# A change to a kernel

A Trainium2 kernel in raw Bass. Each change is traced through the code before it is run; then its result is given, and at the end why.

## The inputs

From the reference program:

~~~python
D_MODEL = 1024
BATCH = 1
SEQ = 512
DEPTH = 4
N_MIXERS = 3
EPS = 1e-6
D_FF = -(-8 * D_MODEL // (3 * 256)) * 256
FOURIER_GROUP = 128
N_FOURIER_GROUPS = D_MODEL // FOURIER_GROUP
S5_GROUP = 16
S5_GROUPS = D_MODEL // S5_GROUP
S5_STATE = 64
S5_DT_MIN = 1e-3
S5_DT_MAX = 1e-1
HEAD_DIM = 64
HEADS_PER_GROUP = D_MODEL // HEAD_DIM
DILATED_GROUPS = ((128, 1), (512, 4), (2048, 16))
N_ATTN_GROUPS = len(DILATED_GROUPS)
N_ATTN_HEADS = N_ATTN_GROUPS * HEADS_PER_GROUP
QKV_WIDTH = N_ATTN_GROUPS * 3 * HEADS_PER_GROUP * HEAD_DIM
ATTN_OUT = HEADS_PER_GROUP * HEAD_DIM
NUM_BUCKETS = 32
MAX_DISTANCE = 1024
N_LAYERS_A = (DEPTH + 2) // 3
N_LAYERS_B = (DEPTH + 1) // 3
N_LAYERS_C = DEPTH // 3
DEPTH_2 = 1
D_MIX = D_MODEL
D_GROUP = D_MIX // 4
N_HEADS = D_GROUP // HEAD_DIM
Q_BLOCK = 128
RWKV_LORA = 32
CONV_WIDTH = 4
LRU_C = 8.0
RMS_EPS = 1e-6
GN_EPS = 64e-5
N_RWKV_SHIFT = 3 * D_GROUP + 2 * RWKV_LORA
N_IN = 14 * D_GROUP + N_HEADS + 2 * RWKV_LORA
def setup_inputs(seed=0):
    out = dict(first_inputs(seed))
    for name, value in second_inputs(seed + 1).items():
        if name != "x":
            out[name + "_2"] = value
    return out
def setup_inputs(seed=0):
    import zlib
    import numpy as np
    out = dict(_drawn_inputs(seed))
    spreads = {}
    factors = {'s5_lambda_re': 64.0,
     'attn_q_gain': 6.541,
     'attn_k_gain': 6.848,
     'b_forget_2': 39.56,
     'rwkv_w2_2': 8.0,
     'rwkv_a0_2': 8.0,
     'rwkv_a2_2': 8.0,
     'rwkv_k_k_2': 8.0,
     'rwkv_k_a_2': 6.366,
     'rwkv_ln_g_2': 7.051,
     'rwkv_ln_b_2': 27.792,
     'lru_conv_b_2': 4.42,
     'lru_b_a_2': 64.0,
     'lru_b_x_2': 64.0}
    for name, (base, spread) in spreads.items():
        noise = np.random.default_rng([zlib.crc32(name.encode()), seed]).standard_normal(out[name].shape)
        drawn = base * np.exp(spread * noise) if base else spread * noise
        out[name] = jnp.asarray(drawn.astype(out[name].dtype))
    for name, factor in factors.items():
        out[name] = (out[name] * factor).astype(out[name].dtype)
    return out
~~~

## The kernel

This version passes the check below. Parts that the changes do not touch are left out, as marked.

~~~python
from contextlib import ExitStack
import numpy as np
import concourse.bass as bass
from concourse import mybir
F32 = mybir.dt.float32
R32 = mybir.dt.float32r
ALU = mybir.AluOpType
ACT = mybir.ActivationFunctionType
AX = mybir.AxisListType.X
RAWS = 2
SLOTS = 3
UT = 16
class Counts:
    def __init__(self):
        self.of, self.known = {}, False
# ... lines 16 to 18 left out
        self.of[key] = (sem, n)
    def at(self, *key):
        return self.of[key] if self.known else (None, 0)
class Nothing:
    def then_inc(self, sem, n):
        return self
class Engine:
# ... lines 26 to 32 left out
    def up(self, *key):
        self.n += 1
        if key:
            self.counts.put(key, self.sem, self.n)
        return self.sem, 1
    def mark(self, *key):
        self.counts.put(key, self.sem, self.n)
    def now(self):
        return self.sem, self.n
    def wait_ge(self, sem, n):
        if self.e is not None and n and n > self.seen.get(sem.name, 0):
            self.seen[sem.name] = n
            self.e.wait_ge(sem, n)
# ... lines 46 to 48 left out
    def bg(self):
        for g in list(self.bgs):
            if next(g, self) is self:
                self.bgs.remove(g)
    def tiles(self, n):
        for _ in range(n):
            yield self.unit, self.place
            self.place += 1
            if self.place == UT:
                self.unit, self.place = self.unit + 1, 0
# ... lines 59 to 61 left out
    def mm(self, out, lhsT, rhs, start, stop):
        if self.e is None:
            return Nothing()
        return self.e.matmul(out, lhsT, rhs, start=start, stop=stop, skip_group_check=True)
    def tr(self, out, a, ident):
        if self.e is None:
            return Nothing()
        return self.e.transpose(out, a, ident)
# ... lines 70 to 73 left out
    def act(self, out, a, f, scale=1.0, bias=0.0, accum=None):
        self.room()
        if f in (ACT.Exp, ACT.Ln):
            self.explogs()
        elif f not in (ACT.Copy, ACT.Identity, ACT.Abs, ACT.Square):
            self.explog = False
        if self.e is None:
            return Nothing()
        if accum is not None:
            return self.e.activation(out, a, f, bias=bias, scale=scale, accum_out=accum)
        return self.e.activation(out, a, f, bias=bias, scale=scale)
    def tt(self, out, a, b, op):
        self.room()
        return Nothing() if self.e is None else self.e.tensor_tensor(out, a, b, op)
    def ts(self, out, a, s1, s2, op0, op1=None):
        self.room()
        if self.e is None:
            return Nothing()
        if op1 is None:
            return self.e.tensor_scalar(out, a, s1, None, op0)
        return self.e.tensor_scalar(out, a, s1, s2, op0, op1)
    def stt(self, out, a, s, b, op0, op1):
        self.room()
        if self.e is None:
            return Nothing()
        return self.e.scalar_tensor_tensor(out=out, in0=a, scalar=s, in1=b, op0=op0, op1=op1)
    def cp(self, out, a):
        self.room()
        return Nothing() if self.e is None else self.e.tensor_copy(out, a)
    def red(self, out, a, op):
        self.room()
        return Nothing() if self.e is None else self.e.tensor_reduce(out, a, AX, op)
    def scan(self, out, a, b, init, op0, op1):
        self.room()
        return Nothing() if self.e is None else self.e.tensor_tensor_scan(out, a, b, init, op0, op1)
    def recip(self, out, a):
        self.room()
        return Nothing() if self.e is None else self.e.reciprocal(out, a)
# ... lines 112 to 119 left out
    def up(self, *key):
        self.n += 16
        if key:
            self.counts.put(key, self.sem, self.n)
        return self.sem, 16
class Ring:
    def __init__(self, banks):
        self.banks, self.of, self.was = banks, {}, {}
        self.start()
    def start(self):
        self.n, self.old, self.held = 0, [None] * len(self.banks), {}
    def take(self, *key, hold=False):
        while self.n % len(self.banks) in self.held.values():
            self.n += 1
        i = self.n % len(self.banks)
        self.n += 1
        self.of[key], self.was[key], self.old[i] = self.banks[i], self.old[i], key
        if hold:
            self.held[key] = i
        return self.banks[i]
    def let(self, *key):
        del self.held[key]
    def __getitem__(self, key):
        return self.of.get(key, self.banks[0])
class Kernel:
# ... lines 145 to 147 left out
        self.at = self.counts.at
    def sb(self, ctx, name, shape, dt=F32):
        return ctx.enter_context(self.nc.sbuf_tensor(f"{name}_", shape, dt))
# ... lines 151 to 160 left out
    def after(self, pe, ring, *key):
        old = ring.was[key]
        return self.at("out", *old) if old else (None, 0)
# ... lines 164 to 171 left out
def load(K, sp, upto):
    while sp.staged <= min(upto, sp.upto):
        u = sp.staged
        if u >= RAWS:
            sp.wait_ge(*K.at("lo", u - RAWS))
        sp.dma(K.raw[u % RAWS][:, :], K.units[u]).then_inc(*K.lane(f"raw{u % RAWS}").up("raw", u))
        sp.staged += 1
def high(K, ac, upto):
    while ac.staged <= min(upto, ac.upto):
        u = ac.staged
        ac.wait_ge(*K.at("raw", u))
        if u >= SLOTS:
            ac.wait_ge(*K.at("used", u - SLOTS))
        ac.act(K.wh[K.slot[u]][:, :], K.raw[u % RAWS][:, :], ACT.Copy).then_inc(*ac.up("hi", u))
        ac.staged += 1
def low(K, dv, upto):
    while dv.staged <= min(upto, dv.upto):
# ... lines 189 to 191 left out
        dv.tt(K.wl[t][:, :], K.raw[u % RAWS][:, :], K.wh[t][:, :].bitcast(F32), ALU.subtract).then_inc(*dv.up("lo", u))
        dv.staged += 1
def loads(K, sp, n):
    for u, j in sp.tiles(n):
        if j == 0:
            load(K, sp, u + 3)
def highs(K, ac, n):
    for u, j in ac.tiles(n):
        if j == 0:
            high(K, ac, u + 2)
def lows(K, dv, n):
# ... lines 203 to 214 stand in the diff
        pe.mm(out, h, rh, k == 0, False)
        pe.mm(out, h, rl, False, False)
        if j == UT - 1:
            pe.mm(out, l, rh, False, k == n - 1).then_inc(*pe.up("used", u))
        elif k == n - 1:
# ... lines 220 to 225 stand in the diff
        if s:
            ac.wait_ge(*K.at("rsum", s - 1))
        ac.act(K.ssq[:, :], K.x[:, 0, :], ACT.Square).then_inc(*ac.up("ss", s, 0))
    else:
        if m > 2:
            ac.wait_ge(*K.at("ss", s, m - 2))
        ac.act(K.sq[m % 2][:, :], K.x[:, m, :], ACT.Square).then_inc(*ac.up("sqr", s, m))
def square_vector(K, dv, s, m):
    if m:
        dv.wait_ge(*K.at("sqr", s, m))
        dv.wait_ge(*K.at("ss", s, m - 1))
        dv.tt(K.ssq[:, :], K.ssq[:, :], K.sq[m % 2][:, :], ALU.add).then_inc(*dv.up("ss", s, m))
# ... lines 238 to 269 left out
def project_tensor(K, pe, s, rhs, first=0, bg=True):
# ... lines 271 to 466 left out
        pe.mm(o, lh, rh, n in (0, 4), False)
# ... lines 468 to 487 left out
def feat_scalar(K, ac, s, gr):
    for hf in range(2):
        b, ph, _ = feat_views(K, s, gr, hf)
# ... lines 491 to 625 left out
    P, d = K.prep, K.d
# ... lines 627 to 632 left out
    for _ in range(PREP_FIRST):
# ... lines 634 to 673 left out
    P = K.prep
# ... lines 675 to 683 left out
    ac.act(u[5], u[1], ACT.Sin, scale=0.5).then_inc(*ac.up("p.s2"))
    for _ in range(PREP_FIRST - 2):
        yield
    for pc in range(16):
        for _ in range(6):
# ... lines 689 to 706 left out
    P = K.prep
# ... lines 708 to 759 left out
    for _ in range(7):
# ... lines 761 to 768 left out
    for _ in range(4):
# ... lines 770 to 816 left out
    P = K.prep
    pw = P.pw
    yield
    for _ in range(6):
# ... lines 821 to 828 left out
    for _ in range(9):
# ... lines 830 to 835 left out
    for _ in range(4):
# ... lines 837 to 848 left out
        for _ in range(8):
# ... lines 850 to 852 left out
    P = K.prep
    ce, wn = P.ce, P.wn
    for _ in range(PREP_FIRST):
        yield
    for pc in range(16):
        for _ in range(6):
# ... lines 859 to 969 left out
        bg = K.gb.take("gt", m)
# ... lines 971 to 1062 left out
def s5_vector(K, dv, g, nxt):
    Z = K.s5
    H, s1 = Z.H, Z.s1
    at = [1, 1]
# ... lines 1067 to 1082 left out
    def step_both():
        far = 128 * (at[0] - at[1]) - 64
        now = bass.AP(H, 128 * at[1] + 64, [[8192, 128], [far, 2], [1, 64]])
        old = bass.AP(H, 128 * at[1] - 64, [[8192, 128], [0, 2], [far, 2], [1, 64]])
# ... lines 1087 to 1103 left out
    dv.deep = 0
# ... lines 1105 to 1107 left out
    for _ in range(LEAD):
# ... lines 1109 to 1133 left out
    dv.deep = 2
# ... lines 1135 to 1174 left out
    sp.upto = len(K.units) - 1
# ... lines 1176 to 1201 left out
    B, d = K.bias, K.d
# ... lines 1203 to 1206 left out
    B = K.bias
# ... lines 1208 to 1213 left out
    B = K.bias
# ... lines 1215 to 1219 left out
    B, d = K.bias, K.d
# ... lines 1221 to 1258 left out
def spans(g):
    if g == 0:
        cuts = [(0, 64), (64, 128), (192, 128), (320, 128), (448, 64)]
# ... lines 1262 to 1300 left out
        for j, (_, n) in enumerate(spans(g)):
# ... lines 1302 to 1309 left out
        for j, (_, n) in enumerate(spans(g)):
# ... lines 1311 to 1351 left out
def scores_vector(K, dv, g, c):
    A = K.att
    i = c % 2
    P, nmx = A.Pm[i], A.nmx
# ... lines 1356 to 1363 left out
    for h in range(2):
        hd = 2 * c + h
        for b0, blocks in enumerate(score_parts(g)):
            b = K.mb["S", g, c, h, b0]
            dv.wait_ge(*K.at("S", g, c, h, b0))
            if blocks == (0, 3):
                dv.tt(P[:, h, 0, 64:256], b[:, 64:256], A.bias[:, hd, 64:256], ALU.add).then_inc(*dv.up())
                first = dv.now()
# ... lines 1372 to 1388 left out
def scores_scalar(K, ac, g, c):
# ... lines 1390 to 1392 left out
    for h in range(2):
        hd = 2 * c + h
# ... lines 1395 to 1400 left out
def products_tensor(K, pe, g, c):
    A = K.att
    i = c % 2
    O = K.gb.take("O", g, c)
    pe.wait_ge(*K.after(pe, K.gb, "O", g, c))
    todo = turned_parts(g)
    def weigh(n):
# ... lines 1408 to 1410 left out
        hd = 2 * c + h
        for y, (x, c0, nk, vt) in enumerate(sub):
# ... lines 1413 to 1423 left out
        for y, (x, c0, nk, _) in enumerate(sub):
# ... lines 1425 to 1715 left out
def take(K, pe, ring, *key, hold=False):
    b = ring.take(*key, hold=hold)
    pe.wait_ge(*K.after(pe, ring, *key))
    pe.rows.pop(id(b), None)
    return b
def pmm(pe, b, row, out, lhsT, rhs, start, stop):
    old, done = pe.rows.get(id(b), (row, None))
    if old != row:
        pe.wait_ge(*done)
    pe.mm(out, lhsT, rhs, start, stop).then_inc(*pe.up())
    pe.rows[id(b)] = (row, pe.now())
# ... lines 1727 to 1734 left out
    for turn in range(2):
# ... lines 1736 to 1747 left out
def proj_tensor(K, pe, *key, hold=False):
    b = K.gb.take(*key, hold=True)
    pe.wait_ge(*K.after(pe, K.gb, *key))
    gemm(K, pe, b, lambda k: (K.hh[:, k, :], K.hl[:, k, :], ("h", 8, k)), 8, (4,))
    pe.mark(*key)
    pe.rows.pop(id(b), None)
    if not hold:
        K.gb.let(*key)
def proj_scalar(K, ac):
    highs(K, ac, 4)
    ac.bg()
    highs(K, ac, 4)
def proj_vector(K, dv):
    lows(K, dv, 4)
    dv.bg()
    lows(K, dv, 4)
def proj_gpsimd(po):
    po.bg()
def proj_sync(K, sp):
# ... lines 1767 to 1776 left out
    X = K.mx
# ... lines 1778 to 1875 left out
    X = K.mx
# ... lines 1877 to 1904 left out
    for _ in range(4):
# ... lines 1906 to 1943 left out
def rwkv_vector(K, dv, pp):
    X = K.mx
# ... lines 1946 to 1974 left out
    dv.wait_ge(*K.at("r.ex", pp))
# ... lines 1976 to 1984 left out
    for n, (o, mi) in enumerate(((LT, 7), (MT, 7), (NB, 6), (NK, 6))):
        dv.wait_ge(*K.at("r.m", pp, n))
# ... lines 1987 to 1993 stand in the diff
    dv.wait_ge(*K.at("r.p", pp, 0))
    dv.tt(half(XX), idb(K), K.mb["r.p", pp, 0].rearrange("p (n x) -> p n x", x=64), ALU.subtract).then_inc(*dv.up("r.X", pp, 0))
    dv.mark("out", "r.p", pp, 0)
    for n in range(1, 6):
        dv.wait_ge(*K.at("r.p", pp, n, 1))
        dv.cp(T1[64:128, :], K.mb["r.p", pp, n, 1][64:128, :]).then_inc(*dv.up("r.T1", pp, n, 1))
        dv.mark("out", "r.p", pp, n, 1)
        yield
        if n < 5:
            dv.wait_ge(*K.at("r.x", pp, n))
            dv.wait_ge(*dv.now())
            dv.tt(XX[:, :], XX[:, :], K.mb["r.x", pp, n], ALU.subtract).then_inc(*dv.up("r.X", pp, n))
# ... lines 2006 to 2047 left out
    X = K.mx
# ... lines 2049 to 2060 left out
    for _ in range(4):
# ... lines 2062 to 2081 left out
def lru_tiles(K):
    Fg = K.mx.Fg
    return (Fg[:, 0:515],) + tuple(Fg[:, 516 * i:516 * i + 512] for i in range(1, 6))
def lru_tensor(K, pe):
    X = K.mx
# ... lines 2087 to 2100 left out
    X = K.mx
# ... lines 2102 to 2108 left out
        for i, (dst, bias) in enumerate(((rg, BA), (ig, BX))):
# ... lines 2110 to 2114 left out
        ac.act(u_, rg, ACT.Tanh, scale=c).then_inc(*ac.up())
        ac.act(a_, rg, ACT.Exp, scale=c).then_inc(*ac.up("l.a", n))
# ... lines 2117 to 2122 left out
    X = K.mx
# ... lines 2124 to 2150 left out
def lru_gpsimd(K, po):
    xr, xc, rg, ig, a_, u_ = lru_tiles(K)
    for n in range(2):
# ... lines 2154 to 2160 left out
        po.wait_ge(*K.at("nf", 8, 7))
        po.cp((K.ssq, K.rs)[n][:, :], rg).then_inc(*po.up("l.h", n))
        yield
# ... lines 2164 to 2201 stand in the diff
            hs = slice(128 * t, 128 * t + 128)
# ... lines 2203 to 2411 stand in the diff
def mixers_tensor(K, pe):
    X = K.mx
    pe.rows = {}
# ... lines 2415 to 2428 left out
    while lru in pe.bgs:
        pe.bg()
    for h in range(4):
        b = take(K, pe, K.mb, "f.cq", h)
        pe.wait_ge(*K.at("f.cum"))
        pe.tr(b[:, 0:4], X.cum[64:68, 128 * h:128 * h + 128], K.ident[64:68, 64:68]).then_inc(*pe.up("f.cq", h))
    def between():
        drain(pe)
        for n in range(3):
            proj_tensor(K, pe, "pr.rkv", 1, n)
        pe.mark("used", pe.unit)
# ... lines 2440 to 2447 stand in the diff
    rstd_tensor(K, pe, 9)
def mixers_scalar(K, ac):
    X = K.mx
    lo, cum, pr = X.lo, X.cum, X.pr
# ... lines 2452 to 2456 left out
    ac.wait_ge(*K.at("pr.lo"))
    ac.act(lo[0:68, 1:513], K.gb["pr.lo"][0:68, :], ACT.Copy).then_inc(*ac.up("out", "pr.lo"))
# ... lines 2459 to 2467 left out
    ac.act(f, f, ACT.Exp, scale=-1.0).then_inc(*ac.up())
    ac.wait_ge(*ac.now())
    ac.act(f, f, ACT.Ln, bias=1.0).then_inc(*ac.up("f.ln"))
# ... lines 2471 to 2475 left out
    rp = X.rp
# ... lines 2477 to 2485 left out
    for m in range(8):
        proj_scalar(K, ac)
        ac.wait_ge(*K.at("pr.g", m))
        ac.act(X.G[:, m, :], K.gb["pr.g", m], ACT.Silu).then_inc(*ac.up("gate", m))
        ac.mark("out", "pr.g", m)
        ac.bg()
    while lru in ac.bgs:
        ac.bg()
    def between():
        drain(ac)
        for n in range(3):
            proj_scalar(K, ac)
# ... lines 2498 to 2505 stand in the diff
        ac.wait_ge(*K.at("y", m))
        ac.act(K.hh[:, m, :], X.G[:, m, :], ACT.Copy).then_inc(*ac.up("gh", 9, m))
    for m in range(8):
        highs(K, ac, 8)
        project_scalar(K, ac, 9, m, None, None)
    rstd_scalar(K, ac, 9)
def mixers_vector(K, dv, g):
    X = K.mx
    lo, cum, pr, rp = X.lo, X.cum, X.pr, X.rp
# ... lines 2515 to 2543 left out
    while lru in dv.bgs:
# ... lines 2545 to 2549 left out
    for h in range(4):
        dv.wait_ge(*K.at("f.cq", h))
        dv.cp(X.cq[:, h, :], K.mb["f.cq", h][:, 0:4]).then_inc(*dv.up("out", "f.cq", h))
    dv.ts(cum[64:68, :], cum[64:68, :], -1.0, None, ALU.mult).then_inc(*dv.up("f.ncu"))
    def between():
        drain(dv)
        for n in range(3):
            proj_vector(K, dv)
# ... lines 2558 to 2565 stand in the diff
        dv.tt(K.hl[:, m, :], X.G[:, m, :], K.hh[:, m, :].bitcast(F32), ALU.subtract).then_inc(*dv.up("h", 9, m))
    for m in range(8):
        lows(K, dv, 8)
        project_vector(K, dv, 9, m, None, ("pj", 9, m))
    dv.wait_ge(*K.at("rs", 9))
    for k in range(8):
        if k > 1:
            dv.wait_ge(*K.at("o.out", k - 2))
        dv.stt(K.htf[k % 2][:, :], K.x[:, k, :], K.gain(9, k), K.rs[:, :], ALU.mult, ALU.mult).then_inc(*dv.up("o.in", k))
def mixers_gpsimd(K, po):
    X = K.mx
# ... lines 2577 to 2595 left out
    while lru in po.bgs:
        po.bg()
    def between():
        drain(po)
        for n in range(3):
# ... lines 2601 to 2608 stand in the diff
    for n, (dst, name) in enumerate(((X.c2[:, :, :], "c2"), (X.w2a[:, :], "w2a"), (X.pr[:, :], "params"))):
        sp.dma(dst, d[name]).then_inc(*K.lane("mixin").up(*(("x.in",) if n == 2 else ())))
    sp.wait_ge(*K.at("z.lw"))
    for n, name in enumerate(("lwa", "lwx")):
        for h in range(4):
            r = slice(64 * (h % 2), 64 * (h % 2) + 64)
            sp.dma(X.lw[r, 2 * n + h // 2, r], d[name][h]).then_inc(*K.lane("lw").up("lw", n, h))
    for n in range(4):
        proj_sync(K, sp)
    for n in range(2):
        proj_sync(K, sp)
    for m in range(8):
        proj_sync(K, sp)
    def between():
# ... lines 2623 to 2630 stand in the diff
        sp.wait_ge(*K.at("o.in", k))
        sp.dma(d["out"][k], K.htf[k % 2][:, :]).then_inc(*K.lane(f"out{k % 2}").up("o.out", k))
    sp.wait_ge(*K.at("o.out", 6))
    sp.wait_ge(*K.at("o.out", 7))
def _tiles(w, cols=None):
    K, M = w.shape
    t = w.reshape(K // 128, 128, M // 128, 128).transpose(2, 0, 1, 3)
    return t.reshape(-1, 128, 128)
# ... lines 2639 to 2641 left out
def _units(t):
    pad = -len(t) % 16
    if pad:
        t = np.concatenate([t, np.zeros((pad, 128, 128), t.dtype)])
    return t.reshape(-1, 16, 128, 128).transpose(0, 2, 1, 3).reshape(-1, 128, 2048)
# ... lines 2647 to 2655 left out
def _dft():
# ... lines 2657 to 2660 left out
    def turn(p, s):
        return 2 * np.pi * ((p[:, None] * s[None, :]) % 512) / 512
# ... lines 2663 to 2666 left out
    cd = np.concatenate([np.cos(b), np.sin(b)], 1).astype(f)
# ... lines 2668 to 2716 left out
def _w_in(w):
# ... lines 2718 to 2720 left out
    fq, fk, fv, fg, ff, sq, sk, sv, sg, rw, rg, lx, lg = (w[:, a:b] for a, b in zip(o, o[1:]))
    low = np.concatenate([rw[:, 768:832], ff, np.zeros((1024, 60), w.dtype)], 1)
    def v(a):
        return a.reshape(8, 128, 256).transpose(1, 0, 2).reshape(1, 128, 2048)
    def qk(q, k):
# ... lines 2726 to 2733 stand in the diff
        p[:, c:c + n] = a.reshape(n, 128).T
    mu = I["rwkv_mu_2"][0]
    put(0, mu[:768], 6)
# ... lines 2737 to 2768 left out
    K.units, K.slot = [], {}
# ... lines 2770 to 2774 left out
        K.slot[u] = (u - (K.first_glu - 1 if u >= K.first_glu else 0)) % SLOTS
def memory(K, ctx):
    sb = lambda name, shape, dt=F32: K.sb(ctx, name, shape, dt)
    pb = [ctx.enter_context(K.nc.psum_tensor(f"ps{i}", [128, 512], F32)) for i in range(8)]
    K.gb = Ring([t[:, :] for t in pb[0:4]])
    K.mb = Ring([t[:, :] for t in pb[4:8]])
    K.raw = [sb(f"raw{i}", [128, 2048]) for i in range(RAWS)]
    K.wh = [sb(f"wh{i}", [128, 2048], R32) for i in range(SLOTS)]
    K.wl = [sb(f"wl{i}", [128, 2048], R32) for i in range(SLOTS)]
    K.x = sb("x", [128, 8, 512])
    K.hh = sb("hh", [128, 8, 512], R32)
    K.hl = sb("hl", [128, 8, 512], R32)
    K.ssq = sb("ssq", [128, 512])
    K.rs = sb("rs", [128, 512])
    K.sq = [sb(f"sq{i}", [128, 512]) for i in range(2)]
    K.htf = [sb(f"htf{i}", [128, 512]) for i in range(2)]
# ... lines 2791 to 2800 stand in the diff
        P = K.prep = Place()
        P.lr, P.li, P.dt = (K.sb(st, n, [128, 64]) for n in ("s5lr", "s5li", "s5dt"))
        P.E = K.sb(st, "s5E", [128, 2, 10, 64])
        P.G = K.sb(st, "s5G", [128, 2, 8, 64])
        P.bc = K.sb(st, "s5bc", [128, 4, 4, 16])
        P.t1, P.t2 = (K.sb(st, f"s5t{i}", [128, 640]) for i in range(2))
        P.ce = K.sb(st, "s5ce", [128, 2, 4, 10, 16])
        P.wn = K.sb(st, "s5wn", [128, 2, 4, 8, 16])
        P.wt = K.sb(st, "s5wt", [128, 4, 2, 128])
        P.dd = K.sb(st, "s5dd", [128, 256])
        P.tk = K.sb(st, "s5tk", [128, 15, 16])
        P.pw = P.ce[:, :, :, :, :].rearrange("p r g s x -> p (r g s x)")[:, 0:1152].rearrange("p (r k g) -> p r k g", r=2, k=9)
        sm = P.wn[:, :, :, :, :].rearrange("p r g s x -> p (r g s x)")[:, 0:512].rearrange("p (k g) -> p k g", k=8)
        P.u = [sm[:, i, :] for i in range(8)]
# ... lines 2815 to 2819 left out
        B = K.bias = Place()
        B.oh = K.sb(st, "oh", [32, BN])
        B.rb = K.sb(st, "rb", [32, 48])
        B.mk = K.sb(st, "mk", [16, BN])
# ... lines 2824 to 2841 left out
            A.V = K.sb(s2, "V", [128, 5, 1024])
# ... lines 2843 to 2857 left out
    for f in (2, 3):
        with ExitStack() as st:
# ... lines 2860 to 2865 stand in the diff
    X.w2a = sb("w2a", [64, 256])
    X.lw = sb("lw", [128, 4, 128])
    X.pr = sb("pr", [128, 40])
    X.lo = sb("lo", [128, 513])
    X.cum = sb("cum", [128, 512])
    X.cq = sb("cq", [128, 4, 4])
    X.rp = sb("rp", [128, 8])
    X.Fg = sb("Fg", [128, 6 * 516])
    X.R = [sb(f"R{i}", [128, 512]) for i in range(18)]
    X.raw = sb("rraw", [128, 513])
# ... lines 2876 to 2881 stand in the diff
                 K.sb(st, f"al{f}", [128, NH, 512], R32))
def fourier_memory(K, st, f, fo=None):
    K.fouriers[f] = (K.sb(st, f"mh{f}", [128, 8, 512], R32), K.sb(st, f"ml{f}", [128, 8, 512], R32),
# ... lines 2885 to 2889 left out
    K.sg, K.ah, K.al = K.ffns[f]
def use_fourier(K, f):
    K.mh, K.ml, K.ph, K.pl, K.fq, K.fo = K.fouriers[f]
# ... lines 2893 to 3027 left out
def rounds(K, tensor_e=None, scalar_e=None, vector_e=None, gpsimd_e=None, sync_e=None):
# ... lines 3029 to 3033 left out
def two_model_stack(nc, d):
# ... lines 3035 to 3038 left out
    with ctx:
        K = Kernel(nc, d)
        K.ctx, K.ffns, K.fouriers = ctx, {}, {}
        weight_units(K)
        memory(K, ctx)
        pe, ac, dv, po, sp = rounds(K)
# ... lines 3045 to 3049 left out
        K.counts.known = True
        K.lanes = {}
# ... lines 3052 to 3055 left out
        def _(e):
            tensor(K, rounds(K, tensor_e=e)[0])
        @block.scalar
        def _(e):
            scalar(K, rounds(K, scalar_e=e)[1])
        @block.vector
        def _(e):
            vector(K, rounds(K, vector_e=e)[2])
        @block.gpsimd
        def _(e):
            gpsimd(K, rounds(K, gpsimd_e=e)[3])
        @block.sync
        def _(e):
# ... lines 3069 to 3076 left out
def _arrays(I):
    dft, cd = _dft()
# ... lines 3079 to 3085 left out
    qk = np.concatenate([I["attn_q_gain"][0], I["attn_k_gain"][0]]).T
# ... lines 3087 to 3103 left out
~~~

## The check

Each version is built for the chip and then run in the instruction-level simulator with its race detector on. The run must end, and the outputs must be finite and agree with the reference within bounds. A version can fail by a data race, a semaphore race, a deadlock, NaN or inf, wrong values, a read of memory that it has not written, or a refusal by the build. The simulator fills memory that was never written with NaN and refuses most reads of bytes that still belong to an earlier tile.

## Change 1, to the kernel above

~~~diff
--- before.py
+++ after.py
@@ -203,12 +203,10 @@
     for u, j in dv.tiles(n):
         if j == 0:
             low(K, dv, u + 2)
-def gemm(K, pe, out, rhs, n, bg=()):
-    for k, (u, j) in enumerate(pe.tiles(n)):
-        if k in bg:
-            pe.bg()
+def gemm_part(K, pe, out, rhs, n, ks):
+    for (u, j), k in zip(pe.tiles(len(ks)), ks):
         h, l = K.w(u, j)
-        if k == 0 or j == 0:
+        if k == ks[0] or j == 0:
             pe.wait_ge(*K.at("lo", u))
         rh, rl, event = rhs(k)
         pe.wait_ge(*K.at(*event))
@@ -220,6 +218,12 @@
             pe.mm(out, l, rh, False, True).then_inc(*pe.up())
         else:
             pe.mm(out, l, rh, False, False)
+def gemm(K, pe, out, rhs, n, bg=()):
+    cuts = (0,) + tuple(bg) + (n,)
+    for i, (a, b) in enumerate(zip(cuts, cuts[1:])):
+        if i:
+            pe.bg()
+        gemm_part(K, pe, out, rhs, n, range(a, b))
 def square_scalar(K, ac, s, m, *event):
     ac.wait_ge(*K.at(*event))
     if m == 0:
@@ -1987,7 +1991,9 @@
         dv.tt(half(o), K.mb["r.m", pp, n].rearrange("p (n x) -> p n x", x=64),
               X.c2[:, mi:mi + 1, :].broadcast_to([128, 8, 64]), ALU.mult).then_inc(*dv.up("r.m2", pp, n))
         dv.mark("out", "r.m", pp, n)
-        yield
+        if n % 2:
+            yield
+            yield
     yield
     dv.wait_ge(*K.at("r.B", pp, 0))
     dv.tt(half(XT), idb(K), half(BT), ALU.subtract).then_inc(*dv.up("r.XT", pp, 0))
@@ -2164,38 +2170,30 @@
 def gated(K, dv, m, y):
     dv.wait_ge(*K.at("gate", m))
     dv.tt(K.mx.G[:, m, :], K.mx.G[:, m, :], y, ALU.mult).then_inc(*dv.up("y", m))
-SEQ = [(h, x) for x in (3, 2, 1, 0) for h in range(2)]
-def score_slots():
-    out, old = [], {}
-    for q in range(32):
-        nb = 2 if q < 8 else 3
-        i = q % nb
-        out.append((i, old.get(i)))
-        old[i] = q
-    return out
-SLOT = score_slots()
+TURNS = 16
+FILLS = (1, 1, 1, 1, 1, 1, 1, 2, 1, 1, 2, 3) + (0,) * 7
+V_ORDER = (0, 1, 2, 3), (3, 2, 1, 0)
 def at_views(K):
     X = K.mx
     Fg = X.Fg
+    q = [Fg[:, 0:512], X.lw[:, :, :].rearrange("p a b -> p (a b)")]
+    k = [Fg[:, 516:1028], X.k1[:, :]]
     V = Fg[:, 1032:1032 + 1024].rearrange("p (t x) -> p t x", t=4)
-    Pm = [Fg[:, 2056:2056 + 512], Fg[:, 2568:2568 + 512], X.raw[:, 0:512]]
+    Pm = [Fg[:, 2056:2056 + 512], Fg[:, 2568:2568 + 512], X.cum[:, :], X.Pm3[:, :]]
+    four = [K.sq[0][:, :], K.sq[1][:, :], K.rs[:, :], K.ssq[:, :]]
     neg = [X.c2[:, 9 + 2 * i:11 + 2 * i, :].rearrange("p a b -> p (a b)") for i in range(3)]
-    return Fg[:, 0:512], Fg[:, 516:1028], V, Pm, [K.sq[0], K.sq[1], K.rs], neg
-def columns(i):
-    return 6 * (i == 2) + i % 2, 7 if i == 2 else 2 + i
-def steps(kind, pp):
-    nb = 2 + (kind + pp > 0)
-    for n in range(9 + nb):
-        yield (n - nb if nb <= n < 8 + nb else None, n if n < 8 else None, n - 1 if 0 < n < 9 else None,
-               n - nb - 1 if n > nb else None)
-def attend_tensor(K, pe, kind, between=None):
-    X = K.mx
-    q_, k_, V, Pm, E1, _ = at_views(K)
+    return q, k, V, Pm, four, neg
+def turn(t, h):
+    x = 3 - t % 4
+    return 2 * t + h, t // 4, x, 128 * (x + 1), 2 * (t % 2) + h
+def fill(e, t):
+    for _ in range(FILLS[t]):
+        next(e.fills)
+def values_tensor_2(K, pe, kind):
     u = pe.unit
     wh, wl = K.wh[K.slot[u]], K.wl[K.slot[u]]
-    for t in range(4):
-        pe.bg()
-        b = take(K, pe, K.gb, "av", kind, t)
+    for n, t in enumerate(V_ORDER[kind]):
+        b = take(K, pe, K.gb, "av", kind, n)
         pe.wait_ge(*K.at("lo", u))
         for k in range(8):
             rh, rl = wh[:, 256 * k:256 * k + 256], wl[:, 256 * k:256 * k + 256]
@@ -2203,209 +2201,260 @@
             pe.mm(b[:, 0:256], K.hh[:, k, hs], rh, k == 0, False)
             pe.mm(b[:, 0:256], K.hh[:, k, hs], rl, False, False)
             m = pe.mm(b[:, 0:256], K.hl[:, k, hs], rh, False, k == 7)
-        m.then_inc(*pe.up("av", kind, t))
-    pe.mark("used", u)
-    pe.unit += 1
-    for pp in range(2):
-        q0 = 8 * (2 * kind + pp)
-        proj_tensor(K, pe, "pr.q", kind, pp)
+        m.then_inc(*pe.up("av", kind, n))
+        if n == 3:
+            pe.mark("used", u)
+            pe.unit += 1
+        yield
+def heads_tensor(K, pe, i):
+    for name in ("pr.q", "pr.k"):
+        b = K.gb.take(name, i, hold=True)
+        pe.wait_ge(*K.after(pe, K.gb, name, i))
+        for ks in (range(4), range(4, 8)):
+            gemm_part(K, pe, b, lambda k: (K.hh[:, k, :], K.hl[:, k, :], ("h", 8, k)), 8, ks)
+            if ks[0]:
+                pe.mark(name, i)
+                pe.rows.pop(id(b), None)
+                K.gb.let(name, i)
+            yield
+def fills_of(K, e, heads, values):
+    yield from heads(K, e, 1)
+    yield from heads(K, e, 2)
+    yield from values(K, e, 1)
+    yield from heads(K, e, 3)
+def attend_tensor(K, pe, between):
+    X = K.mx
+    q_, k_, V, Pm, four, _ = at_views(K)
+    for hd in range(4):
+        b = take(K, pe, K.mb, "f.b", hd)
+        pe.wait_ge(*K.at("f.ncu"))
+        pe.mm(b, K.ident[64:68, 64 + hd:65 + hd].broadcast_to([4, 128]), X.cum[64:68, :], True, True).then_inc(*pe.up("f.b", hd))
+    for _ in values_tensor_2(K, pe, 0):
         pe.bg()
-        proj_tensor(K, pe, "pr.k", kind, pp)
+    for _ in heads_tensor(K, pe, 0):
         pe.bg()
-        O = take(K, pe, K.gb, "aO", kind, pp, hold=True)
-        for turn, score, finish, weigh in steps(kind, pp):
-            if turn is not None:
-                h, x = SEQ[turn]
-                b = take(K, pe, K.mb, "aT", q0 + turn)
-                pe.wait_ge(*K.at("a2.P", q0 + turn))
+    pe.fills = fills_of(K, pe, heads_tensor, values_tensor_2)
+    for t in range(TURNS + 3):
+        if t == 4:
+            between()
+        if 3 <= t:
+            i, n = turn(t - 3, 0)[1], (t - 3) % 4
+            if n == 0:
+                O = take(K, pe, K.gb, "aO", i, hold=True)
+            for h in range(2):
+                pe.wait_ge(*K.at("a2.PT", turn(t - 3, h)[0]))
+            pe.wait_ge(*K.at("out", "av", i // 2, 3))
+            x = turn(t - 3, 0)[2]
+            for kk in range(x + 1):
+                for h in range(2):
+                    c = 64 * (2 * (i % 2) + h)
+                    pmm(pe, O, 0, O[64 * h:64 * h + 64, 128 * x:128 * x + 128], V[:, kk, c:c + 64],
+                        K.htf[h][:, 128 * kk:128 * kk + 128], kk == 0, kk == x)
+            pe.mark("a2.w", t - 3)
+            if n == 3:
+                pe.mark("aO", i)
+                K.gb.let("aO", i)
+        if 2 <= t < TURNS + 2:
+            for h in range(2):
+                q, i, x, n, w = turn(t - 2, h)
+                b = take(K, pe, K.mb, "aT", q)
+                pe.wait_ge(*K.at("a2.P", q))
                 for kk in range(x + 1):
-                    m = pe.tr(b[:, 128 * kk:128 * kk + 128], Pm[SLOT[q0 + turn][0]][:, 128 * kk:128 * kk + 128], K.ident)
-                m.then_inc(*pe.up("aT", q0 + turn))
-            if score is not None:
-                h, x = SEQ[score]
+                    m = pe.tr(b[:, 128 * kk:128 * kk + 128], Pm[w][:, 128 * kk:128 * kk + 128], K.ident)
+                m.then_inc(*pe.up("aT", q))
+        if t < TURNS:
+            if t > 8:
+                for h in range(2):
+                    K.mb.let("aS", turn(t - 1, h)[0])
+            for h in range(2):
+                q, i, x, n, w = turn(t, h)
                 r = slice(64 * h, 64 * h + 64)
-                n = 128 * (x + 1)
-                b = take(K, pe, K.mb, "aS", q0 + score, hold=kind == 1)
-                pe.wait_ge(*K.at("a2.q", kind, pp))
-                pe.wait_ge(*K.at("a2.k", kind, pp))
-                pmm(pe, b, h, b[:, 0:n], q_[r, 128 * x:128 * x + 128], k_[r, 0:n], True, kind == 1)
-                if kind == 0:
-                    hd = 2 * pp + h
-                    pe.wait_ge(*K.at("f.ncu"))
-                    pmm(pe, b, 2, b[:, 0:n], K.ident[64:68, 64 + hd:65 + hd].broadcast_to([4, 128]), X.cum[64:68, 0:n], False, True)
-                pe.mark("aS", q0 + score)
-                pe.bg()
-            if finish is not None and kind == 1:
-                K.mb.let("aS", q0 + finish)
-            if weigh is not None:
-                h, x = SEQ[weigh]
-                q = q0 + weigh
-                pe.wait_ge(*K.at("a2.PT", q))
-                pe.wait_ge(*K.at("out", "av", kind, 3))
-                for kk in range(x + 1):
-                    pmm(pe, O, 0, O[64 * h:64 * h + 64, 128 * x:128 * x + 128], V[:, kk, 64 * (2 * pp + h):64 * (2 * pp + h) + 64],
-                        K.htf[q % 2][:, 128 * kk:128 * kk + 128], kk == 0, kk == x)
-                pe.mark("a2.w", q)
-                pe.bg()
-        pe.mark("aO", kind, pp)
-        K.gb.let("aO", kind, pp)
-        if between and pp == 0:
+                b = take(K, pe, K.mb, "aS", q, hold=i > 1)
+                pe.wait_ge(*K.at("a2.q", i))
+                pe.wait_ge(*K.at("a2.k", i))
+                pe.mm(b[:, 0:n], q_[i % 2][r, 128 * x:128 * x + 128], k_[i % 2][r, 0:n], True, True).then_inc(*pe.up("aS", q))
+        elif t == TURNS:
+            for h in range(2):
+                K.mb.let("aS", turn(TURNS - 1, h)[0])
+        pe.bg()
+        fill(pe, t)
+        pe.bg()
+        pe.bg()
+def values_scalar_2(K, ac, kind):
+    V = at_views(K)[2]
+    for n, t in enumerate(V_ORDER[kind]):
+        if n == 0:
+            high(K, ac, ac.unit + 2)
+        ac.wait_ge(*(K.at("a2.w", 4 + n) if kind else K.at("l.h", 1)))
+        ac.wait_ge(*K.at("av", kind, n))
+        ac.act(V[:, t, :], K.gb["av", kind, n][:, 0:256], ACT.Copy).then_inc(*ac.up("out", "av", kind, n))
+        if n == 3:
+            ac.unit += 1
+        yield
+def heads_scalar(K, ac, i):
+    for name in ("pr.q", "pr.k"):
+        highs(K, ac, 4)
+        yield
+        highs(K, ac, 4)
+        if name == "pr.q":
+            ac.wait_ge(*K.at("pr.q", i))
+            ac.wait_ge(*(K.at("aS", 8 * i - 9) if i > 1 else K.at("l.h", 1)))
+            ac.act(at_views(K)[0][i % 2], K.gb["pr.q", i], ACT.Copy, scale=0.125).then_inc(*ac.up("a2.q", i))
+            ac.mark("out", "pr.q", i)
+        yield
+def attend_scalar(K, ac, between):
+    X = K.mx
+    q_, k_, V, Pm, four, _ = at_views(K)
+    for hd in range(4):
+        ac.wait_ge(*K.at("f.b", hd))
+        ac.wait_ge(*K.at("y", 6))
+        ac.wait_ge(*K.at("y", 7))
+        ac.act(four[hd], K.mb["f.b", hd], ACT.Copy).then_inc(*ac.up("out", "f.b", hd))
+    for _ in values_scalar_2(K, ac, 0):
+        ac.bg()
+    for _ in heads_scalar(K, ac, 0):
+        ac.bg()
+    ac.fills = fills_of(K, ac, heads_scalar, values_scalar_2)
+    def sticks_end(t):
+        for h in range(2):
+            q, i, x, n, w = turn(t, h)
+            ac.wait_ge(*K.at("a2.lg", q))
+            ac.act(Pm[w][:, 0:n], Pm[w][:, 0:n], ACT.Exp).then_inc(*ac.up("a2.P", q))
+    for t in range(TURNS + 3):
+        if t == 4:
             between()
-def attend_scalar(K, ac, kind, between=None):
-    X = K.mx
-    q_, k_, V, Pm, E1, _ = at_views(K)
-    for t in range(4):
-        ac.bg()
-        if t == 0:
-            high(K, ac, ac.unit + 2)
-            if kind:
-                ac.wait_ge(*K.at("aO", 0, 1))
-            else:
-                ac.wait_ge(*K.at("l.h", 1))
-        ac.wait_ge(*K.at("av", kind, t))
-        ac.act(V[:, t, :], K.gb["av", kind, t][:, 0:256], ACT.Copy).then_inc(*ac.up("out", "av", kind, t))
-    ac.unit += 1
-    for pp in range(2):
-        q0 = 8 * (2 * kind + pp)
-        proj_scalar(K, ac)
-        if pp or kind:
-            ac.wait_ge(*K.at("aO", *((kind, 0) if pp else (0, 1))))
-        ac.wait_ge(*K.at("pr.q", kind, pp))
-        ac.act(q_, K.gb["pr.q", kind, pp], ACT.Copy, scale=0.125).then_inc(*ac.up("a2.q", kind, pp))
-        ac.mark("out", "pr.q", kind, pp)
-        ac.bg()
-        proj_scalar(K, ac)
-        ac.bg()
-        for turn, score, finish, weigh in steps(kind, pp):
-            if turn is not None:
-                q, n = q0 + turn, 128 * (SEQ[turn][1] + 1)
+        if 2 <= t < TURNS + 2:
+            for h in range(2):
+                q, i, x, n, w = turn(t - 2, h)
                 ac.wait_ge(*K.at("aT", q))
-                if q > 1:
-                    ac.wait_ge(*K.at("a2.w", q - 2))
-                ac.act(K.htf[q % 2][:, 0:n], K.mb["aT", q][:, 0:n], ACT.Copy).then_inc(*ac.up("a2.PT", q))
+                if t > 2:
+                    ac.wait_ge(*K.at("a2.w", t - 3))
+                ac.act(K.htf[h][:, 0:n], K.mb["aT", q][:, 0:n], ACT.Copy).then_inc(*ac.up("a2.PT", q))
                 ac.mark("out", "aT", q)
-            if score is not None:
-                q, n = q0 + score, 128 * (SEQ[score][1] + 1)
-                if kind == 1:
-                    i, old = SLOT[q]
-                    e1 = E1[i][:, 0:n]
+        if t < TURNS:
+            for h in range(2):
+                q, i, x, n, w = turn(t, h)
+                if i < 2:
+                    ac.wait_ge(*K.at("a2.mx", q))
+                    ac.act(Pm[w][:, 0:n], Pm[w][:, 0:n], ACT.Exp, bias=X.rp[:, w:w + 1], accum=X.rp[:, 4 + w:5 + w]).then_inc(*ac.up("a2.ex", q))
+                else:
+                    e1 = four[w][:, 0:n]
                     ac.wait_ge(*K.at("aS", q))
-                    ac.wait_ge(*K.at("a2.e1", old))
+                    ac.wait_ge(*(K.at("a2.e1", q - 4) if q > 19 else K.at("a2.mx", 15)))
                     ac.act(e1, K.mb["aS", q][:, 0:n], ACT.Abs).then_inc(*ac.up())
                     ac.wait_ge(*ac.now())
                     ac.act(e1, e1, ACT.Exp, scale=-1.0).then_inc(*ac.up())
                     ac.wait_ge(*ac.now())
                     ac.act(e1, e1, ACT.Ln, bias=1.0).then_inc(*ac.up("a2.ln", q))
-                ac.bg()
-            if finish is not None:
-                q, n = q0 + finish, 128 * (SEQ[finish][1] + 1)
-                i = SLOT[q][0]
-                w = Pm[i][:, 0:n]
-                if kind == 0:
-                    c0, c1 = columns(i)
-                    ac.wait_ge(*K.at("a2.mx", q))
-                    ac.act(w, w, ACT.Exp, bias=X.rp[:, c0:c0 + 1], accum=X.rp[:, c1:c1 + 1]).then_inc(*ac.up("a2.ex", q))
-                else:
-                    ac.wait_ge(*K.at("a2.lg", q))
-                    ac.act(w, w, ACT.Exp).then_inc(*ac.up("a2.P", q))
-            if weigh is not None:
-                ac.bg()
-        if between and pp == 0:
-            between()
-def attend_vector(K, dv, kind, between=None):
-    X = K.mx
-    q_, k_, V, Pm, E1, (NEGC, NEGS, ONS) = at_views(K)
+        ac.bg()
+        if 8 < t <= TURNS:
+            sticks_end(t - 1)
+        fill(ac, t)
+        ac.bg()
+        ac.bg()
+def values_vector_2(K, dv, kind):
     for t in range(4):
-        dv.bg()
         if t == 0:
             low(K, dv, dv.unit + 2)
-    dv.unit += 1
-    for pp in range(2):
-        q0 = 8 * (2 * kind + pp)
-        proj_vector(K, dv)
+        if t == 3:
+            dv.unit += 1
+        yield
+def heads_vector(K, dv, i):
+    for name in ("pr.q", "pr.k"):
+        lows(K, dv, 4)
+        yield
+        lows(K, dv, 4)
+        if name == "pr.k":
+            dv.wait_ge(*K.at("pr.k", i))
+            dv.wait_ge(*(K.at("aS", 8 * i - 9) if i > 1 else K.at("l.h", 1)))
+            dv.cp(at_views(K)[1][i % 2], K.gb["pr.k", i]).then_inc(*dv.up("a2.k", i))
+            dv.mark("out", "pr.k", i)
+        yield
+def attend_vector(K, dv, between):
+    X = K.mx
+    q_, k_, V, Pm, four, (NEGC, NEGS, ONS) = at_views(K)
+    for _ in values_vector_2(K, dv, 0):
         dv.bg()
-        proj_vector(K, dv)
-        if pp or kind:
-            dv.wait_ge(*K.at("aO", *((kind, 0) if pp else (0, 1))))
-        else:
-            dv.wait_ge(*K.at("l.h", 1))
-        dv.wait_ge(*K.at("pr.k", kind, pp))
-        dv.cp(k_, K.gb["pr.k", kind, pp]).then_inc(*dv.up("a2.k", kind, pp))
-        dv.mark("out", "pr.k", kind, pp)
+    for _ in heads_vector(K, dv, 0):
         dv.bg()
-        for turn, score, finish, weigh in steps(kind, pp):
-            if score is not None:
-                h, x = SEQ[score]
-                hd = 2 * pp + h
-                q, n = q0 + score, 128 * (x + 1)
-                i, old = SLOT[q]
-                c0, c1 = columns(i)
-                w, dg, b = Pm[i], slice(128 * x, n), K.mb["aS", q]
-                if kind == 0:
-                    c = X.cq[:, x, hd:hd + 1]
-                    dv.wait_ge(*K.at("aS", q))
-                    if old is not None:
-                        dv.wait_ge(*K.at("aT", old))
-                    dv.wait_ge(*K.at("l.h", 1))
-                    dv.stt(w[:, dg], b[:, dg], c, NEGC, ALU.add, ALU.add).then_inc(*dv.up())
-                    if x:
-                        dv.ts(w[:, 0:128 * x], b[:, 0:128 * x], c, None, ALU.add).then_inc(*dv.up())
-                    dv.mark("out", "aS", q)
-                    dv.wait_ge(*dv.now())
-                    dv.red(X.rp[:, c0:c0 + 1], w[:, 0:n], ALU.max).then_inc(*dv.up())
-                    dv.wait_ge(*dv.now())
-                    dv.ts(X.rp[:, c0:c0 + 1], X.rp[:, c0:c0 + 1], -1.0, None, ALU.mult).then_inc(*dv.up("a2.mx", q))
-                dv.bg()
-            if finish is not None:
-                h, x = SEQ[finish]
-                q, n = q0 + finish, 128 * (x + 1)
-                i, old = SLOT[q]
-                c0, c1 = columns(i)
-                w, dg, b = Pm[i], slice(128 * x, n), K.mb["aS", q]
-                if kind == 0:
-                    dv.wait_ge(*K.at("a2.ex", q))
-                    dv.recip(X.rp[:, c1:c1 + 1], X.rp[:, c1:c1 + 1]).then_inc(*dv.up())
-                    dv.wait_ge(*dv.now())
-                    dv.ts(w[:, 0:n], w[:, 0:n], X.rp[:, c1:c1 + 1], None, ALU.mult).then_inc(*dv.up("a2.P", q))
-                    dv.mark("a2.e1", q)
-                else:
-                    e1 = E1[i][:, 0:n]
-                    dv.wait_ge(*K.at("a2.ln", q))
-                    dv.stt(e1, b[:, 0:n], 0.0, e1, ALU.max, ALU.add).then_inc(*dv.up())
-                    dv.wait_ge(*dv.now())
-                    dv.tt(e1[:, dg], e1[:, dg], ONS, ALU.mult).then_inc(*dv.up())
-                    dv.wait_ge(*K.at("aT", old))
-                    dv.wait_ge(*dv.now())
-                    dv.scan(w[:, 0:n][:, ::-1], K.ones[:, 0:1].broadcast_to([128, n]), e1[:, ::-1], 0.0,
-                            ALU.mult, ALU.subtract).then_inc(*dv.up("a2.e1", q))
-                    dv.wait_ge(*dv.now())
-                    dv.tt(w[:, 0:n], w[:, 0:n], b[:, 0:n], ALU.add).then_inc(*dv.up("out", "aS", q))
-                    dv.wait_ge(*dv.now())
-                    dv.tt(w[:, dg], w[:, dg], NEGS, ALU.add).then_inc(*dv.up("a2.lg", q))
-            if weigh is not None:
-                dv.bg()
-        dv.wait_ge(*K.at("aO", kind, pp))
-        gated(K, dv, 2 * kind + pp, K.gb["aO", kind, pp])
-        dv.mark("out", "aO", kind, pp)
-        if between and pp == 0:
+    dv.fills = fills_of(K, dv, heads_vector, values_vector_2)
+    for t in range(TURNS + 3):
+        if t == 4:
             between()
-def attend_others(K, e, kind, proj, between=None):
+        for h in range(2) if t < TURNS else ():
+            q, i, x, n, w = turn(t, h)
+            p, dg, b = Pm[w], slice(128 * x, n), K.mb["aS", q]
+            if i < 2:
+                hd = 2 * i + h
+                dv.wait_ge(*K.at("aS", q))
+                dv.wait_ge(*K.at("out", "f.b", 3))
+                if q > 3:
+                    dv.wait_ge(*K.at("aT", q - 4))
+                dv.stt(p[:, 0:n], b[:, 0:n], X.cq[:, x, hd:hd + 1], four[hd][:, 0:n], ALU.add, ALU.add).then_inc(*dv.up("out", "aS", q))
+                dv.wait_ge(*dv.now())
+                dv.tt(p[:, dg], p[:, dg], NEGC, ALU.add).then_inc(*dv.up())
+                dv.wait_ge(*dv.now())
+                dv.red(X.rp[:, w:w + 1], p[:, 0:n], ALU.max).then_inc(*dv.up())
+                dv.wait_ge(*dv.now())
+                dv.ts(X.rp[:, w:w + 1], X.rp[:, w:w + 1], -1.0, None, ALU.mult).then_inc(*dv.up("a2.mx", q))
+            else:
+                e1 = four[w][:, 0:n]
+                dv.wait_ge(*K.at("a2.ln", q))
+                dv.stt(e1, b[:, 0:n], 0.0, e1, ALU.max, ALU.add).then_inc(*dv.up())
+                dv.wait_ge(*dv.now())
+                dv.tt(e1[:, dg], e1[:, dg], ONS, ALU.mult).then_inc(*dv.up())
+                dv.wait_ge(*K.at("aT", q - 4))
+                dv.wait_ge(*dv.now())
+                dv.scan(p[:, 0:n][:, ::-1], K.ones[:, 0:1].broadcast_to([128, n]), e1[:, ::-1], 0.0,
+                        ALU.mult, ALU.subtract).then_inc(*dv.up("a2.e1", q))
+                dv.wait_ge(*dv.now())
+                dv.tt(p[:, 0:n], p[:, 0:n], b[:, 0:n], ALU.add).then_inc(*dv.up("out", "aS", q))
+                dv.wait_ge(*dv.now())
+                dv.tt(p[:, dg], p[:, dg], NEGS, ALU.add).then_inc(*dv.up("a2.lg", q))
+        for h in range(2) if t < 8 else ():
+            q, i, x, n, w = turn(t, h)
+            dv.wait_ge(*K.at("a2.ex", q))
+            dv.recip(X.rp[:, 4 + w:5 + w], X.rp[:, 4 + w:5 + w]).then_inc(*dv.up())
+            dv.wait_ge(*dv.now())
+            dv.ts(Pm[w][:, 0:n], Pm[w][:, 0:n], X.rp[:, 4 + w:5 + w], None, ALU.mult).then_inc(*dv.up("a2.P", q))
+        dv.bg()
+        if t > 3 and t % 4 == 2:
+            i = (t - 3) // 4
+            dv.wait_ge(*K.at("aO", i))
+            gated(K, dv, i, K.gb["aO", i])
+            dv.mark("out", "aO", i)
+        fill(dv, t)
+        dv.bg()
+        dv.bg()
+def attend_gpsimd(K, po, between):
+    for _ in range(8):
+        po.bg()
+    for t in range(TURNS + 3):
+        if t == 4:
+            between()
+        for _ in range(3):
+            po.bg()
+def values_sync(K, sp, kind):
     for t in range(4):
-        e.bg()
-        if t == 0 and proj is proj_sync:
-            load(K, e, e.unit + 3)
-    e.unit += 1
-    for pp in range(2):
-        for _ in range(2):
-            proj(K, e) if proj is proj_sync else proj(e)
-            e.bg()
-        for turn, score, finish, weigh in steps(kind, pp):
-            if score is not None:
-                e.bg()
-            if weigh is not None:
-                e.bg()
-        if between and pp == 0:
+        if t == 0:
+            load(K, sp, sp.unit + 3)
+        if t == 3:
+            sp.unit += 1
+        yield
+def heads_sync(K, sp, i):
+    for _ in range(4):
+        loads(K, sp, 4)
+        yield
+def attend_sync(K, sp, between):
+    for _ in values_sync(K, sp, 0):
+        pass
+    for _ in heads_sync(K, sp, 0):
+        pass
+    sp.fills = fills_of(K, sp, heads_sync, values_sync)
+    for t in range(TURNS + 3):
+        if t == 4:
             between()
+        fill(sp, t)
 def drain(e):
     while e.bgs:
         e.bg()
@@ -2440,8 +2489,7 @@
         pe.skip()
         pe.bgs.append(rwkv_tensor(K, pe, 1))
         pe.bg()
-    attend_tensor(K, pe, 0, between)
-    attend_tensor(K, pe, 1)
+    attend_tensor(K, pe, between)
     drain(pe)
     pe.mark("x.pe")
     project_tensor(K, pe, 9, lambda k: (K.hh[:, k, :], K.hl[:, k, :], ("h", 9, k)))
@@ -2498,8 +2546,7 @@
         ac.skip()
         ac.bgs.append(rwkv_scalar(K, ac, 1))
         ac.bg()
-    attend_scalar(K, ac, 0, between)
-    attend_scalar(K, ac, 1)
+    attend_scalar(K, ac, between)
     drain(ac)
     ac.wait_ge(*K.at("x.pe"))
     for m in range(8):
@@ -2558,8 +2605,7 @@
         dv.skip()
         dv.bgs.append(rwkv_vector(K, dv, 1))
         dv.bg()
-    attend_vector(K, dv, 0, between)
-    attend_vector(K, dv, 1)
+    attend_vector(K, dv, between)
     drain(dv)
     for m in range(8):
         dv.wait_ge(*K.at("gh", 9, m))
@@ -2601,8 +2647,7 @@
             proj_gpsimd(po)
         po.bgs.append(rwkv_gpsimd(K, po, 1))
         po.bg()
-    attend_others(K, po, 0, proj_gpsimd, between)
-    attend_others(K, po, 1, proj_gpsimd)
+    attend_gpsimd(K, po, between)
     drain(po)
 def mixers_sync(K, sp):
     X, d = K.mx, K.d
@@ -2623,8 +2668,7 @@
         for n in range(3):
             proj_sync(K, sp)
         sp.skip()
-    attend_others(K, sp, 0, proj_sync, between)
-    attend_others(K, sp, 1, proj_sync)
+    attend_sync(K, sp, between)
     for m in range(8):
         loads(K, sp, 8)
     for k in range(8):
@@ -2726,8 +2770,9 @@
         return _units(_tiles(np.concatenate([q[:, 0:128], k[:, 0:128], q[:, 128:], k[:, 128:]], 1)))
     def rkv(p):
         return np.concatenate([rw[:, 256 * i + 128 * p:256 * i + 128 * p + 128] for i in range(3)], 1)
+    sqk = qk(sq, sk)
     return np.concatenate([_units(_tiles(np.concatenate([low, rkv(0), lx], 1))), _units(_tiles(np.concatenate([fg, sg, rg, lg], 1))),
-                           v(fv), qk(fq, fk)[0:1], _units(_tiles(rkv(1))), qk(fq, fk)[1:2], v(sv), qk(sq, sk)])
+                           v(fv), qk(fq, fk), _units(_tiles(rkv(1))), sqk[0:1], v(sv), sqk[1:2]])
 def _params(I):
     p = np.zeros((128, 40), np.float32)
     def put(c, a, n):
@@ -2791,10 +2836,11 @@
     K.gains = sb("gains", [128, 80])
     K.gain = lambda g, k: K.gains[:, 8 * g + k:8 * g + k + 1]
     K.cst = sb("cst", [128, 384])
-    K.cdh = sb("cdh", [128, 256], R32)
-    K.cdl = sb("cdl", [128, 256], R32)
-    K.l8 = sb("l8", [128, 2, 2, 64])
     ep = sb("eps", [128, 2])
+    first = ExitStack()
+    K.cdh = K.sb(first, "cdh", [128, 256], R32)
+    K.cdl = K.sb(first, "cdl", [128, 256], R32)
+    K.l8 = K.sb(first, "l8", [128, 2, 2, 64])
     K.eps, K.epg = ep[:, 0:1], ep[:, 1:2]
     K.ident, K.ones, K.bones = K.cst[:, 0:128], K.cst[:, 128:256], K.cst[:, 256:384]
     with ExitStack() as st:
@@ -2860,6 +2906,7 @@
             ffn_memory(K, st, f)
     with ExitStack() as st:
         fourier_memory(K, st, 3)
+    first.close()
     X = K.mx = Place()
     X.G = sb("G", [128, 8, 512])
     X.c2 = sb("c2", [128, 15, 64])
@@ -2876,6 +2923,8 @@
     X.pc = sb("pc", [128, 8])
     X.ST = [sb(f"ST{i}", [128, 64]) for i in range(2)]
     X.SA = sb("SA", [128, 128])
+    X.k1 = sb("k1", [128, 512])
+    X.Pm3 = sb("Pm3", [128, 384])
     X.p1 = lambda i: X.pr[:, i:i + 1]
 def ffn_memory(K, st, f):
     K.ffns[f] = ([K.sb(st, f"sg{f}{i}", [128, 512]) for i in range(2)], K.sb(st, f"ah{f}", [128, NH, 512], R32),
~~~

### Trace

1. Hunks in order.
 - `gemm` is split into `gemm_part` over a range `ks`, with `pe.bg()` between cuts.
 - `rwkv_vector`: the yields around `r.m` are regrouped.
 - Attention is rewritten: 16 turns of two heads; Pm slots 2 and 3 are `X.cum` and `X.Pm3`; q/k are doubled into `X.lw` and `X.k1`; `four` is sq0, sq1, rs, ssq; `X.rp` columns 0-7; new events `f.b`; new `fills` generators.
 - Callers make one attend call each.
 - `_w_in` reorders the units.
 - `cdh`, `cdl`, `l8` move into a stack that closes before X; `k1` and `Pm3` are added.

2. `gemm_part`. Does the tile cursor advance if the loop is cut at 4? In `zip(pe.tiles(len(ks)), ks)` the generator is the first argument, so zip resumes it after the fourth pair; `self.place += 1` runs and it ends. `k == n - 1` still uses n=8, so the last tile of the second part stops the group. `k == ks[0]` only adds a `lo` wait. For `bg=(4,)`, cuts are (0,4,8) with one `bg` before k=4, as before.

3. Unit order. Weights are now v(fv), q0k0, q1k1, rkv(1) as 24 tiles padded to two units, sq0k0, v(sv), sq1k1. Engines consume values 0, heads 0, then fills. `FILLS` gives one each at t=0..3: heads 1, all four steps, one unit. `between()` runs at t=4: 24 tiles, then skip. Fills at t=4..7 are 1,1,1,2: heads 2, then av step 0. At t=8,9 come av steps 1 and 2; at t=10 av step 3 and heads 3 step 0; at t=11 three steps. The sum is 16 yields, equal to 4+4+4+4, and the tuple has 19 entries for t=0..18. Order and counts match on tensor, scalar, vector and sync.

4. V reuse. Values 1 write tiles 3,2,1,0, each after `K.at("a2.w", 4 + n)`. Turn 4 has i=1, x=3 and is the last reader of tile 3; turn 5 (x=2) is the last of tile 2; and so on. PE marks `a2.w` 4 at t=7 before its fill, and the scalar wait for n=0 sits in the fill of t=7. For n=3 it is turn 7, at t=10. The next weigh, turn 8 at t=11, waits `out av 1 3`. Ordered.

5. q/k reuse. `aS` 8i-9 gives 7 for i=2 and 15 for i=3, the last scores of heads i-2. `q[1]` is `X.lw`, 4·128=512 wide, written after `l.h` 1, downstream of the LRU gate products. `k1` is fully written before use. `a2.k` 1 comes at t=3, needed at t=4; heads 3 end at t=11, needed at t=12.

6. Pm slots. `w = 2 * (t % 2) + h`. Slot 3 occurs only at odd t, where x is 2 or 0, so n is at most 384 and `Pm3 [128, 384]` fits. Slot 2 overwrites `X.cum`; is it still read? `f.b` matmuls read rows 64:68, and the first write waits `out f.b 3`, whose scalar copy follows all four matmuls. The `f.cq` transposes precede `f.ncu`. Slots 0 and 1 in Fg follow the vector's `l.h` 1 wait in heads 0. Rewrites wait `aT` q-4.

7. `four`. rs and ssq carry the LRU output; scalar waits `y` 6 and 7 before copying. In the second kind, q=16..19 wait `a2.mx` 15, after every `stt` that reads `four`; later ones wait `a2.e1` q-4, the last reader. Final Square into `ssq` comes after scalar has waited `a2.lg` 31. Any RWKV use of sq, rs or ssq is in left-out lines.

8. Turn pipeline at t=0, 9, 18.
 - t=0: PE scores q=0,1; vector makes mx, scalar ex, vector P. Closed by `a2.mx`, `a2.ex`.
 - t=9: PE weighs turn 6 (PT set by scalar at t=8), transposes turn 7, drops the hold on turn 8's two banks, scores turn 9. Vector's scan waits `aT` of turn 7, already issued. Scalar copies aT, does Abs/Exp/Ln, then `sticks_end(8)`; its `a2.lg` came from vector at t=8.
 - t=18: PE weighs turn 15, marks `aO` 3; vector has 18%4=2, i=3, and gates it.
 `htf[h]` is rewritten only after `a2.w` t-3, issued earlier in the same PE turn. No cycle appears in the printed lines.

9. PSUM. At most two `aS` banks are held in mb, leaving two for aT. In gb, the attention code holds `aO` plus one projection bank. During `between`, `aO` 0 is held, so three pr.rkv blocks take the other three banks; heads 2 then need their `out`, whose RWKV readers are left out. The two heads' scores use row halves 0 and 1 but separate banks, so no two row tiles write one bank. The O products interleave h over `O[64 * h:...]`, different quadrants; the Trainium skill's PSUM page says `first_mm` clears the bank only on the quadrants written, so neither head loses its bits.

10. `rp`. Earlier `columns` gave 0,1,6 and 2,3,7, never 4 or 5. Now `accum=X.rp[:, 4 + w:5 + w]` writes 4 and 5 from t=0, and 6 and 7 from t=1, while RWKV parts run. Who else reads them? `rp = X.rp` is filled and read in left-out lines; LRU readers are finished, an RWKV reader cannot be excluded. Among attention's own uses, `red` of q+4 follows `a2.ex` q, and the accumulation of q+4 follows mx, which follows `aT` q and hence P(q).

11. RWKV yields. Four yields before and after; vector consumes n=1 and n=3 one step earlier. If PE produces n=1 one step later, is there a loop? Between two PE `bg` calls PE mostly needs vector work issued before that step, such as scores and P of earlier turns, and `lo` two units ahead. A one-step lead does not close a cycle in the printed lines.

12. Memory. Freed: 1024+1024+1024=3072 bytes; added: 2048+1536=3584. Net 512. The X tensors come to about 83.6 KB, against about 49 KB for the FFN block at NH=11. `first.close()` follows the inner blocks, in stack order. Fourier 3 finishes before the norm that feeds X.G's writers.

13. Operands: the new `stt` reads one PSUM and one SBUF tensor, scalar pointer in SBUF; matmul operands match in partitions 64h. Legal.

14. Weighing. No fault follows from the printed lines. The riskiest new accesses are `rp` columns 4-5 beside RWKV, which no printed line settles, and the write over `X.cum`, closed by `dv.wait_ge(*K.at("out", "f.b", 3))`. The forecast is a pass, with wrong values or a race through `rp`, or a ring stall, as the remaining risk.

Verdict before the run: it passes the check (chance of passing: 64 in 100).

### Result

The version passed the check. It also gave the right result on a Trainium2 chip.

## Why change 1 passed

A near version was refused by the build:

~~~text
AssertionError: ran out of SBUF while allocating tensor fq01_ (dt.float32[128, 512]); need 2048B, have 1856B (base=227488, top=229344)
  line 3087, in two_model_stack: memory(K, ctx)
  line 2860, in memory: fourier_memory(K, s2, 0, [P.wt[:, :, :, :].rearrange("p g r x -> p (g r x)")[:, 256 * i:256 * i + 256] for i in range(2)])
  line 2931, in fourier_memory: [K.sb(st, f"fq{f}{i}", [128, 512]) for i in range(2)],
  line 150, in sb: return ctx.enter_context(self.nc.sbuf_tensor(f"{name}_", shape, dt))
~~~

From that version to this one:

~~~diff
--- before.py
+++ after.py
@@ -1992,5 +1992,7 @@
               X.c2[:, mi:mi + 1, :].broadcast_to([128, 8, 64]), ALU.mult).then_inc(*dv.up("r.m2", pp, n))
         dv.mark("out", "r.m", pp, n)
-        yield
+        if n % 2:
+            yield
+            yield
     yield
     dv.wait_ge(*K.at("r.B", pp, 0))
@@ -2176,7 +2178,7 @@
     Fg = X.Fg
     q = [Fg[:, 0:512], X.lw[:, :, :].rearrange("p a b -> p (a b)")]
-    k = [Fg[:, 516:1028], K.cd[:, :].bitcast(F32)]
+    k = [Fg[:, 516:1028], X.k1[:, :]]
     V = Fg[:, 1032:1032 + 1024].rearrange("p (t x) -> p t x", t=4)
-    Pm = [Fg[:, 2056:2056 + 512], Fg[:, 2568:2568 + 512], X.cum[:, :], K.l8w[:, :]]
+    Pm = [Fg[:, 2056:2056 + 512], Fg[:, 2568:2568 + 512], X.cum[:, :], X.Pm3[:, :]]
     four = [K.sq[0][:, :], K.sq[1][:, :], K.rs[:, :], K.ssq[:, :]]
     neg = [X.c2[:, 9 + 2 * i:11 + 2 * i, :].rearrange("p a b -> p (a b)") for i in range(3)]
@@ -2835,9 +2837,9 @@
     K.gain = lambda g, k: K.gains[:, 8 * g + k:8 * g + k + 1]
     K.cst = sb("cst", [128, 384])
-    K.cd = sb("cd", [128, 512], R32)
-    K.cdh, K.cdl = K.cd[:, 0:256], K.cd[:, 256:512]
-    K.l8w = sb("l8", [128, 384])
-    K.l8 = K.l8w[:, 0:256].rearrange("p (a b x) -> p a b x", a=2, b=2)
     ep = sb("eps", [128, 2])
+    first = ExitStack()
+    K.cdh = K.sb(first, "cdh", [128, 256], R32)
+    K.cdl = K.sb(first, "cdl", [128, 256], R32)
+    K.l8 = K.sb(first, "l8", [128, 2, 2, 64])
     K.eps, K.epg = ep[:, 0:1], ep[:, 1:2]
     K.ident, K.ones, K.bones = K.cst[:, 0:128], K.cst[:, 128:256], K.cst[:, 256:384]
@@ -2905,4 +2907,5 @@
     with ExitStack() as st:
         fourier_memory(K, st, 3)
+    first.close()
     X = K.mx = Place()
     X.G = sb("G", [128, 8, 512])
@@ -2921,4 +2924,6 @@
     X.ST = [sb(f"ST{i}", [128, 64]) for i in range(2)]
     X.SA = sb("SA", [128, 128])
+    X.k1 = sb("k1", [128, 512])
+    X.Pm3 = sb("Pm3", [128, 384])
     X.p1 = lambda i: X.pr[:, i:i + 1]
 def ffn_memory(K, st, f):
~~~

The easiest place to break was SBUF space, and not in the mixers: it is the earlier phase where `fourier_memory(K, s2, 0, ...)` stacks its tiles. The near version widened a tensor that lives through that phase. `K.cd`, which joins `cdh` and `cdl`, took 512·4 = 2048 bytes, no more than the two before, but `K.l8w` took 384·4 = 1536 where `l8` had 1024, 3584 in all, so that attention could borrow them as the second `k` and the fourth `Pm`. The message reports a need of 2048 bytes for `fq01_` with 1856 left, a shortfall of 192.

This version keeps `cdh`, `cdl` and `l8` at 1024 each, 3072 together, exactly the old footprint. That gives 512 bytes back: 1856 + 512 = 2368, so `fq01_` fits with 320 to spare.

The larger buffers, `X.k1` (2048) and `X.Pm3` (1536), come only after `first.close()` has released the 3072, and after the Fourier and FFN scopes have closed, so their net 512 bytes fall in a later phase. `Pm3` is 384 wide because slot 3 occurs only at odd turns, where x is 2 or 0.

The deciding rule is the allocator's, from the message. The regrouped `r.m` yields also differ, but play no part in that refusal.

The trace in hindsight. Step 12 took up the space question: its 3072 freed, 3584 added and net 512 recount correctly, as does 83.6 KB for X. It compared X only with the FFN block and missed the nested Fourier 0 phase, the tight place; what holds there is that `first` keeps the old 3072. Steps 7, 9, 10 and 11 rested partly on left-out RWKV lines. The pass shows no race there in the simulated run, so the doubt over `rp` columns 4 and 5 and the ring stall did not materialise; the chip run separately gave the right result.

To carry over. When a late phase borrows or enlarges buffers, check the SBUF total in every earlier phase where those buffers are already live, especially the fullest nested scope; opening them after earlier scopes close moves the cost to the later phase.
